# A change to a kernel

A Trainium2 kernel in raw Bass. Each change is traced through the code before it is run; then its result is given, and at the end why.

## The inputs

From the reference program:

~~~python
D_MODEL = 1024
BATCH = 1
SEQ = 256
DEPTH = 1
EPS = 1e-6
NEG = -1e30
A_HEADS = 8
A_KV_HEADS = 2
A_HEAD_DIM = 64
WINDOW = 128
BLOCK = 128
N_BUCKETS = 32
MAX_DISTANCE = 128
B_HEADS = 8
Q_LORA = 384
KV_LORA = 256
NOPE_DIM = 64
ROPE_DIM = 32
V_DIM = 64
ROPE_THETA = 10000.0
A_WIDTH = A_HEADS * A_HEAD_DIM
B_WIDTH = B_HEADS * V_DIM
MIX_WIDTH = A_WIDTH + B_WIDTH
IN_SPLITS = (A_WIDTH, A_KV_HEADS * A_HEAD_DIM, A_KV_HEADS * A_HEAD_DIM, Q_LORA, KV_LORA, ROPE_DIM)
IN_WIDTH = sum(IN_SPLITS)
N_EXPERTS = 16
EXPERT_FF = 1024
CAPACITY_FACTOR = 2
DEPTH_2 = 2
N_MIXERS = 2
S5_GROUP = 16
S5_GROUPS = D_MODEL // S5_GROUP
S5_STATE = 64
S5_CHUNK = 128
DT_MIN = 1e-3
DT_MAX = 1e-1
FOX_HEADS = 16
FOX_HEAD_DIM = D_MODEL // FOX_HEADS
Q_BLOCK = 128
FGATE_B_LO = 2.0
FGATE_B_HI = 6.0
D_FF = 2816
CONV_W = 3
N_S5 = (DEPTH_2 + 1) // 2
N_FOX = DEPTH_2 // 2
_drawn_inputs = setup_inputs
def setup_inputs(seed=0):
    out = dict(first_inputs(seed))
    for name, value in second_inputs(seed + 1).items():
        if name != "x":
            out[name + "_2"] = value
    return out
def setup_inputs(seed=0):
    import zlib
    import numpy as np
    out = dict(_drawn_inputs(seed))
    spreads = {}
    factors = {'a_sink': 8.0,
     'norm_g_2': 8.0,
     'ada_b_2': 5.599,
     's5_lam_re_2': 64.0,
     's5_lam_im_2': 64.0,
     's5_log_dt_2': 64.0,
     's5_b_re_2': 64.0,
     's5_b_im_2': 64.0,
     's5_c_re_2': 64.0,
     's5_c_im_2': 64.0,
     'ffn_conv_b_2': 8.0,
     'final_g_2': 32.78}
    for name, (base, spread) in spreads.items():
        noise = np.random.default_rng([zlib.crc32(name.encode()), seed]).standard_normal(out[name].shape)
        drawn = base * np.exp(spread * noise) if base else spread * noise
        out[name] = __import__('jax').numpy.asarray(drawn.astype(out[name].dtype))
    for name, factor in factors.items():
        out[name] = (out[name] * factor).astype(out[name].dtype)
    return out
~~~

## The kernel

This version passes the check below. Parts that the changes do not touch are left out, as marked.

~~~python
from contextlib import ExitStack
import concourse.bass as bass
import numpy as np
from concourse import mybir
F32 = mybir.dt.float32
I32 = mybir.dt.int32
F32R = mybir.dt.float32r
ALU = mybir.AluOpType
ACT = mybir.ActivationFunctionType
AX = mybir.AxisListType
ds = bass.ds
P = 128
D = 1024
T = 256
NT = T // P
NC = D // P
# ... lines 17 to 44 left out
SLOTS = 6
SLOT = 4096
# ... lines 47 to 80 left out
    half = BUCKETS // 2
# ... lines 82 to 96 left out
def weight_plan():
    order, slot_of, nth, before, high_slot = [], {}, {}, {}, {}
    uses, holds, at = [0] * SLOTS, [None] * SLOTS, 0
    def load(name, n=1, times=1, apart=False, to=None):
# ... lines 101 to 103 left out
        for i in range(first, first + n):
            order.append((name, i))
            slot_of[name, i], nth[name, i], before[name, i] = at, uses[at], [holds[at]]
# ... lines 107 to 109 left out
            if apart:
                high_slot[name, i] = at
# ... lines 112 to 129 left out
    uses[slot_of["expert", SLOTS - 1]] -= 1
# ... lines 131 to 140 left out
    load("fox", 1, apart=True, to=4)
    load("fox", 1, apart=True, to=2)
    for first in (0, 4, 2, 0):
        load("fox", 1, apart=True, to=first)
    load("fox", 1, apart=True, to=4)
    load("fox", 1, apart=True, to=2)
    load("up1", 2, NF // 2, to=0)
    load("down1", 2, NF // 2, to=4)
    return order, slot_of, nth, before, high_slot
def released(name, i):
# ... lines 151 to 155 left out
        return "qkv_mm", 4 * (i + 1)
    if name == "w_o":
        return "wo_mm", 2 * (i + 1)
    if name == "expert":
        return "expert_mm", SLOTS * (NE - 1) + i + 1
# ... lines 161 to 171 stand in the diff
    order, slot_of, nth_of, before, high_slot = weight_plan()
    line_dram = nc.dram_tensor("bias_line", [AH, BANK], F32).ap()
    gate_dram = nc.dram_tensor("forget_sums", [FH, T], F32).ap()
    with ExitStack() as ctx:
# ... lines 176 to 178 left out
        def S(name):
            if name not in sems:
                sems[name] = ctx.enter_context(nc.semaphore(name))
            return sems[name]
        ps = ctx.enter_context(nc.psum_tensor("ps", [P, 8, BANK], F32))
        with nc.sbuf_tensor("ring", [P, SLOTS, SLOT], F32) as ring:
            pass
        ringr = sb("ring_parts", [P, SLOTS, SLOT], F32R)
        X = sb("X", [P, NT, D])
        with nc.sbuf_tensor("XH", [P, 2 * NT * D], F32) as XH:
            pass
        XHr = sb("XH_parts", [P, 2 * NT * D], F32R)
        XN = XH[:, 0:NT * D].rearrange("p (t n) -> p t n", t=NT)
        XNr = XHr[:, 0:NT * D].rearrange("p (c t) -> p c t", c=NC)
        HT = XH[:, NT * D:2 * NT * D].rearrange("p (c t) -> p c t", c=NC)
# ... lines 194 to 207 left out
        warm = sb("warm", [P, 1])
        adaS = sb("adaS", [P, 2, BANK])
        WN = 21520
        with nc.sbuf_tensor("W", [P, WN], F32) as W:
            pass
        SPLIT = sb("W_parts", [P, WN], F32R)
        def carve(*sizes):
            at, parts = 0, []
            for n in sizes:
                parts.append(W[:, at:at + n])
# ... lines 218 to 233 left out
        ident = K("ident")
# ... lines 235 to 298 left out
        uT_ = W[:, at:at + NC * T]
        at += NC * T
        Bst_ = W[:, at:at + 2 * 1024]
        at += 2 * 1024
        Cst_ = W[:, at:at + 2 * 1024]
        at += 2 * 1024
        S5_LOW = at
        Kx_ = W[:, at:at + 2 * SL * P]
        at += 2 * SL * P
        xs_ = W[:, at:at + 2 * 8 * (TJ + 1)]
        at += 2 * 8 * (TJ + 1)
        dt_ = W[:, at:at + 2 * T].rearrange("p (b t) -> p b t", b=2)
# ... lines 311 to 322 left out
        GBs = E_[:, 0:D]
# ... lines 324 to 329 left out
        dh, dl = (split_part(at + i * 2 * D, 2 * D, "p (b n) -> p b n", b=2) for i in range(2))
        at += 4 * D
# ... lines 332 to 335 left out
        sl = XNf[:, 1028:1028 + 2 * T].rearrange("p (b t) -> p b t", b=2)
        fg = kc[:, CONST["mask"][0]:CONST["mask"][0] + D]
        def low_at(at):
            return split_part(at, NC * T, "p (c t) -> p c t", c=NC)
        s5l, yl, y2h, y2l = low_at(S5_LOW), low_at(5 * D), low_at(0), low_at(2 * D)
# ... lines 341 to 347 stand in the diff
        kTl = split_part(17216, AKV * T, "p (h t) -> p h t", h=AKV)
        kTf = W[:, 17728:17728 + AKV * T].rearrange("p (h t) -> p h t", h=AKV)
        antiR = SPLIT[:, 18240:18240 + P]
        Lh = split_part(18368, AH * 384, "p (h j) -> p h j", h=AH)
        xgh = SPLIT[:, 2 * D:2 * D + NT * D]
        xgl = SPLIT[:, 4 * D:4 * D + NT * D]
        GallR = SPLIT[:, 6 * D:6 * D + NT * BANK].rearrange("p (t n) -> p t n", t=NT)
        (GBx, fqT_, fkT_, fv_, nf_, ft_, PT2_) = carve(D, NC * T, NC * T, NT * D, FH * 384, 4 * T, 2 * BANK)
# ... lines 356 to 364 left out
        APART = [("s5", i) for i in range(6)] + [("fox", i) for i in range(8)]
        def apart_high(act, n):
            name = APART[n]
            act.wait_ge(filled_sem[slot_of[name]], filled_at(*name))
            act.activation(ringr[:, high_slot[name], :], ring[:, slot_of[name], :], ACT.Copy
                           ).then_inc(S("w_high"), 1)
        def apart_low(eng, n, half):
            name = APART[n]
            a = slice(half * SLOT // 2, (half + 1) * SLOT // 2)
            eng.wait_ge(S("w_high"), n + 1)
            eng.tensor_tensor(ringr[:, slot_of[name], a], ring[:, slot_of[name], a],
                              ringr[:, high_slot[name], a].bitcast(F32), ALU.subtract
                              ).then_inc(S("w_low"), 1)
        def w_in_part(i, half):
            raw, high, w = slot_of["w_in", i], high_slot["w_in", i], Z_COLS[i][1]
            a = slice(half * NC * w // 2, (half + 1) * NC * w // 2)
            return ring[:, raw, a], ringr[:, raw, a], ringr[:, high, a]
        def w_in_high(copy, i, half, wait):
            if half == 0:
                wait(filled_sem[high_slot["w_in", i]], 16)
            else:
                wait(filled_sem[slot_of["w_in", i]], filled_at("w_in", i))
            raw, _, high = w_in_part(i, half)
            copy(high, raw).then_inc(S("w_in_high"), 1)
        def w_in_low(v, i, half):
            v.wait_ge(S("w_in_high"), 2 * i + half + 1)
            raw, low, high = w_in_part(i, half)
            v.tensor_tensor(low, raw, high.bitcast(F32), ALU.subtract).then_inc(S("w_in_low"), 1)
        filled_sem = [S(f"slot{i}_filled") for i in range(SLOTS)]
        N_PARAMS = 6
        IDENT = CONST["ident"][1]
# ... lines 396 to 403 left out
        class Chain:
            def __init__(self, eng, name):
                self.eng, self.sem, self.n, self.i, self.per, self.m = eng, S(name), 0, None, 0, 0
            def __call__(self, ins):
                ins.then_inc(self.sem, 1)
                if self.i is None:
                    self.n += 1
                    self.eng.wait_ge(self.sem, self.n)
                else:
                    self.m += 1
                    self.eng.wait_ge(self.sem, self.i * self.per + (self.n + self.m))
            def mark(self, ins):
                ins.then_inc(self.sem, 1)
# ... lines 417 to 421 left out
            def wait(self, value):
                self.eng.wait_ge(self.sem, value)
# ... lines 424 to 431 left out
        def _(sp):
            for t in range(NT):
                sp.dma_start(X[:, t, :], x[0, t * P:(t + 1) * P, :]).then_inc(S(f"x{t}_loaded"), 16)
            def begin(name, i):
                for past in before[name, i]:
                    if past:
                        sem, value = released(*past)
                        sp.wait_ge(S(sem), value)
# ... lines 440 to 447 left out
            def ffn_tiles(k, i, first):
                for b in range(2):
                    for name, n, src, parts in ((f"up{k}", 2048, (up0, up1)[k], ("up_low",)),
# ... lines 451 to 453 left out
                        else:
                            s = slot_of[name, b]
# ... lines 456 to 458 left out
            for name, i in order:
                if name == "w_in":
                    a, n = Z_COLS[i]
                    s, half = begin(name, i), NC * n // 2
                    sp.dma_start(ring[:, s, 0:half], w_in[:, NC * a:NC * a + half]).then_inc(filled_sem[high_slot[name, i]], 16)
# ... lines 464 to 491 left out
                elif name == "fox":
# ... lines 493 to 497 left out
            for t in range(NT):
                sp.wait_ge(S("final"), t + 1)
                sp.dma_start(out[0, t * P:(t + 1) * P, :], XN[:, t, :]).then_inc(S("out_written"), 16)
            sp.wait_ge(S("out_written"), 16 * NT)
        @block.tensor
        def _(pe):
            def filled(name, i, more=0):
                s = slot_of[name, i]
                pe.wait_ge(filled_sem[s], filled_at(name, i, more))
                return ring[:, s, :]
# ... lines 508 to 524 stand in the diff
                    if c % 2:
                        last.then_inc(S("xn_turned"), 1)
            def ht_ready(k):
                pe.wait_ge(S("ht_act"), k + 1)
                pe.wait_ge(S("ht_dve"), k + 1)
            def first_ready(k):
                pe.wait_ge(S("ht_act"), k + 1)
                pe.wait_ge(S("ht_low0"), SPLIT_TURNS.index(k) + 1)
            def second_ready(k):
                pe.wait_ge(S("ht_dve"), k + 1)
            def ada_product(n):
# ... lines 536 to 542 left out
                for c in range(NC):
                    j = c % 4
                    last = mm(ps[32 * j:32 * j + 32, 7, :], silz[:, c, STEPS - 1 - m:STEPS + 31 - m], w[:, c, :],
                              m == 0 and c < 4, m == STEPS - 1 and c >= 4, tile_position=(0, 32 * j))
                last.then_inc(S("ada_mm"), 1)
            def ada_turn(layer):
                pe.wait_ge(S("ada_copied"), layer + 1)
                for k in range(4):
                    last = mm(ps[:, 7, STEPS * k:STEPS * k + STEPS], adaS[:, layer % 2, k * P:k * P + P],
                              K("sel4")[:, 0:STEPS], True, True)
                last.then_inc(S("ada_turned"), 1)
            def part_ready(name, i, half):
                if name == "w_o":
                    pe.wait_ge(S("wo_low"), 2 * i + half + 1)
                else:
                    pe.wait_ge(S("w_low"), 2 * APART.index((name, i)) + half + 1)
            def parts(name, i):
                part_ready(name, i, 0)
                return [ringr[:, s, :].rearrange("p (c n) -> p c n", c=NC) for s in (high_slot[name, i],
                                                                                     slot_of[name, i])]
            def rows_by_parts(name, i, lh, ll, banks, sem, turned=None, by_pairs=None):
                wh, wl = parts(name, i)
                quarters = [(t, c) for c in (0, 4) for t in range(NT)] if turned is not None else [(0, 0), (0, 4),
                                                                                                   (1, 0), (1, 4)]
                for n, (t, c0) in enumerate(quarters):
                    if c0 and not any(c for _, c in quarters[:n]):
                        part_ready(name, i, 1)
                        if turned is not None:
                            second_ready(turned)
                    for c in range(c0, c0 + 4):
                        if by_pairs and t == 0 and c % 2 == 0:
                            pe.wait_ge(S(by_pairs), c // 2 + 1)
                        for j, (l, w) in enumerate(((lh, wh), (ll, wh), (lh, wl))):
                            last = mm(ps[:, banks[t], :], l[:, c, t * P:t * P + P], w[:, c, :], c + j == 0,
                                      c == NC - 1 and j == 2)
                    if c0:
                        last.then_inc(S(sem), 1)
            def features(name, i, rh, rl, banks, sem, second_half=None, turned=None):
                wh, wl = parts(name, i)
                for n, (f, c0) in enumerate(((0, 0), (2, 0), (0, 4), (2, 4), (1, 0), (1, 4), (3, 0), (3, 4))):
# ... lines 583 to 592 left out
                    if f % 2 and c0:
                        last.then_inc(S(sem), 1)
# ... lines 595 to 602 left out
            for n, (_, w) in enumerate(Z_COLS):
                wh, wl = (ringr[:, x_, 0:NC * w].rearrange("p (c n) -> p c n", c=NC)
# ... lines 605 to 709 left out
            def outputs(g):
                u, t, half, n = half_unit(g // 2)
                pe.wait_ge(S("pt_copied"), g + 1)
                if g % 4 == 0 and u:
                    pe.wait_ge(S("o_copied"), u)
# ... lines 715 to 729 left out
            def attention(first, between):
                scores(first)
                scores(first + 1)
                for s in range(first, first + 8):
                    turn_probs(2 * s)
                    turn_probs(2 * s + 1)
                    if s < first + 6:
                        scores(s + 2)
                    between(s)
                    outputs(2 * s)
                    outputs(2 * s + 1)
# ... lines 741 to 786 left out
            def expert(i, b):
# ... lines 788 to 819 left out
                for s_, (src, sem) in enumerate(((Gs, "g_copied"), (Us, "u_copied"))):
                    pe.wait_ge(S(sem), at(1, 1))
# ... lines 822 to 915 left out
            def ffn(k, turned):
                turn(turned)
                for b in range(4, 8):
                    mm(ps[:, b, :], zb[0:1, 0:P], zb[0:1, :], True, False)
                def up(i, b, first=False):
                    pe.wait_ge(S("up_low"), i * 2 + (NF * k + b + 1))
                    for a in range(2):
                        for c in range(NC):
                            if first and a == 0 and c == NC // 2:
                                second_ready(turned)
                            for j, (w, h) in enumerate(((uh, HTh), (ul, HTh), (uh, HTl))):
                                last = mm(ps[:, b, a * T:a * T + T], w[:, b, a, c * P:c * P + P], h[:, c, :],
                                          c + j == 0, c == NC - 1 and j == 2)
                    last.then_inc(S("up_mm"), 1)
                def down(i, b, closing=False):
                    pe.wait_ge(S("down_low"), i * 2 + (NF * k + b + 1))
                    pe.wait_ge(S("g_ready"), i * 2 + (NF * k + b + 1))
                    for n in range(2):
                        for t in range(NT):
                            for g, w in ((gh, dh), (gl, dh), (gh, dl)):
                                last = mm(ps[:, 4 + 2 * n + t, :], g[:, b, t * P:t * P + P],
                                          w[:, b, BANK * n:BANK * n + BANK], False, False)
                            if closing and n + t < 2:
                                closed(4 + 2 * n + t)
                    last.then_inc(S("down_mm"), 1)
                    if closing:
                        closed(7)
                def closed(b):
                    mm(ps[:, b, :], zb[0:1, 0:P], zb[0:1, :], False, True).then_inc(S("ffn_mm"), 1)
                first_ready(turned)
                up(0, 0, True)
                gate_rows(2 * k + 1, (2, 3))
                with pe.Fori(0, NF // 2 - 1) as i:
                    up(i, 1)
                    down(i, 0)
                    up(i + 1, 0)
                    down(i, 1)
                up(NF // 2 - 1, 1)
                down(NF // 2 - 1, 0)
                down(NF // 2 - 1, 1, True)
            ffn(0, 4)
            turn(5)
            first_ready(5)
            for i in range(2):
                features("fox", i, XNr, foxl, (2 * i, 2 * i + 1), "fox_mm", turned=None if i else 5)
            for i in range(2):
                features("fox", 2 + i, XNr, foxl, (4 + 2 * i, 5 + 2 * i), "fox_mm")
            pe.wait_ge(S("fk_copied"), 1)
            for c in range(NC):
                last = mm(ps[0:FH, 4, 0:T], wf[:, c, :], HT[:, c, :], c == 0, c == NC - 1)
            last.then_inc(S("f_mm"), 1)
            pe.wait_ge(S("fq_copied"), 4)
            rows_by_parts("fox", 4, XNr, foxl, (0, 1), "fox_mm")
            pe.wait_ge(S("F_parts"), 2)
            pe.wait_ge(S("fk_copied"), 4)
            for t in range(NT):
                last = pe.transpose(ps[:, 5, t * FH:t * FH + FH], ft[0:FH, 0, t * P:t * P + P],
                                    K("ident")[0:FH, 0:FH])
            last.then_inc(S("f_mm"), 1)
            gate_rows(2, (6, 7))
# ... lines 976 to 987 stand in the diff
            act.dma_start(kc[:, 0:IDENT], cons[:, 0:IDENT]).then_inc(S("ident_loaded"), 16)
            act.dma_start(pc[:, :], cols).then_inc(S("cols_loaded"), 16)
            act.dma_start(kc[:, IDENT:], cons[:, IDENT:]).then_inc(S("params"), 16)
            act.dma_start(pr[:, :], rows.partition_broadcast(P)).then_inc(S("params"), 16)
# ... lines 992 to 995 left out
            def root(k, before, value, scaled=True):
                own(act.activation(warm[:, :], ident[:, 0:1], ACT.Sqrt))
                act.wait_ge(S(before), value)
                act.activation(XN[:, 1, :], X[:, 1, :], ACT.Square, accum_out=ss[:, 1:2]
# ... lines 1000 to 1002 left out
                if scaled:
                    act.wait_ge(S("rs_ready"), k + 1)
                    for half, done in ((0, "xn_first1"), (1, "xn_normed1")):
                        a = slice(half * BANK, half * BANK + BANK)
                        act.activation(XN[:, 1, a], X[:, 1, a], ACT.Copy, scale=rs[:, 1:2]).then_inc(S(done), 1)
            def features_in(k, scale, bias, split=None):
                for c in range(4):
                    act.wait_ge(S("xn_turned"), 4 * k + c // 2 + 1)
                    last = act.activation(HT[:, c, :], ps[:, c // 2, (c % 2) * T:(c % 2) * T + T],
                                          ACT.Identity if bias else ACT.Copy,
                                          **({"bias": bias(c)} if bias else {}), scale=scale(c) if scale else 1.0)
                if split:
                    own(last)
                    act.wait_ge(S("xn_turned"), 4 * k + 4)
                    last = act.activation(split[0][:, 0:4, :], HT[:, 0:4, :], ACT.Copy)
                last.then_inc(S("ht_act"), 1)
                if split:
                    act.wait_ge(S("ht_wide"), SPLIT_TURNS.index(k) + 1)
                    act.activation(split[0][:, 4:8, :], HT[:, 4:8, :], ACT.Copy).then_inc(S("ht_high"), 1)
            def ada_copy(layer):
                act.wait_ge(S("ada_mm"), STEPS * (layer + 1))
                act.activation(adaS[:, layer % 2, :], ps[:, 7, :], ACT.Copy).then_inc(S("ada_copied"), 1)
            def ada_keep(layer):
                act.wait_ge(S("ada_turned"), layer + 1)
                act.activation(modraw[:, layer, :].rearrange("p (m k) -> p k m", k=4),
                               ps[:, 7, 0:4 * STEPS].rearrange("p (k m) -> p k m", k=4), ACT.Copy
                               ).then_inc(S("ada_kept"), 1)
            def wo_high(i, half):
                raw, high = slot_of["w_o", i], high_slot["w_o", i]
                a = slice(half * SLOT // 2, (half + 1) * SLOT // 2)
                act.wait_ge(filled_sem[raw], filled_at("w_o", i))
                act.activation(ringr[:, high, a], ring[:, raw, a], ACT.Copy).then_inc(S("wo_high"), 1)
            def exponentials(s):
# ... lines 1036 to 1040 left out
                for h in range(4 * (s % 2), 4 * (s % 2) + 4):
                    src = score(h, n) if u < 4 else Pex[:, h, 0:n]
                    act.activation(Pex[:, h, 0:n], src, ACT.Exp, bias=ngm[:, u, h:h + 1], scale=scale,
                                   accum_out=den[:, u, h:h + 1]).then_inc(S("exp_done"), 1)
                if u < 2 and s % 2:
                    act.activation(snk[:, u, :], snk[:, u, :], ACT.Exp).then_inc(S("sink_exp"), 1)
# ... lines 1047 to 1052 left out
            for n in (1, 2):
                for half in range(2):
                    w_in_high(lambda o, i: act.activation(o, i, ACT.Copy), n, half, act.wait_ge)
            for n, (a, w) in enumerate(Z_COLS):
# ... lines 1057 to 1059 left out
                for t in range(NT):
                    act.wait_ge(S("z_mm"), 2 * n + t + 1)
                    act.activation(z[:, t, a:a + w], ps[:, 2 * n + t, 0:w], ACT.Copy).then_inc(S("z_copied"), 1)
                if n == 0:
                    act.wait_ge(S("line_mm"), 1)
                    act.activation(lineS[:, 0:LINE], ps[0:AH, 6, 0:LINE], ACT.Copy).then_inc(S("line_copied"), 1)
# ... lines 1066 to 1082 left out
            for g in range(8):
# ... lines 1084 to 1088 left out
                if g < 4:
                    act.activation(qb[:, t, 384 * n:384 * n + 384], ps[:, g, 0:384],
                                   ACT.Copy).then_inc(S("qkv_copied"), 1)
                else:
                    act.activation(kv[:, t, BANK * n:BANK * n + BANK], ps[:, (4, 5, 6, 0)[g - 4], :],
                                   ACT.Copy).then_inc(S("qkv_copied"), 1)
# ... lines 1095 to 1125 left out
            act.activation(xgh, XNf, ACT.Copy).then_inc(S("rows_high"), 1)
# ... lines 1127 to 1135 left out
            def gathered(half):
                for c in range(NC):
                    act.wait_ge(S("xe_mm"), half * NC + (c | 1) + 1)
                    act.activation(xeA[:, c, half * T:half * T + T], ps[:, 4 + c // 2, (c % 2) * T:(c % 2) * T + T],
                                   ACT.Copy, scale=C("ln2", c)).then_inc(S("xe_copied"), 1)
            gathered(0)
            def expert(i, b):
# ... lines 1143 to 1149 left out
                act.activation(Gs.rearrange("p (b n) -> p b n", b=2), ps[:, 0:2, :],
                               ACT.Copy).then_inc(S("g_copied"), 1)
                act.wait_ge(S("sct_mm"), at(1, 1))
                act.activation(ScT[:, :], ps[:, 7, 0:T], ACT.Copy).then_inc(S("sct_copied"), 1)
# ... lines 1154 to 1156 left out
                act.activation(Ys[:, 0:BANK], ps[:, 5, :], ACT.Copy).then_inc(S("y0_copied"), 1)
# ... lines 1158 to 1203 left out
            for ct in range(NC):
# ... lines 1205 to 1216 left out
                if ct == 4:
                    act.wait_ge(S("y_copied"), 4)
                    act.activation(XNr[:, 0:4, :], HT[:, 0:4, :], ACT.Copy).then_inc(S("y_high"), 1)
# ... lines 1220 to 1222 left out
            act.activation(XNr[:, 4:8, :], HT[:, 4:8, :], ACT.Copy).then_inc(S("y_high"), 1)
            apart_high(act, 4)
            act.wait_ge(S("gate_mm"), 1)
            act.activation(GBs.rearrange("p (b n) -> p b n", b=2), ps[:, 6:8, :], ACT.Copy
# ... lines 1227 to 1231 left out
            apart_high(act, 5)
            def ffn(k, turned, layer, roots):
                def up_high(i, b, first=False):
                    name = f"up{k}"
                    act.wait_ge(filled_sem[slot_of[name, b]], filled_at(name, b, i))
                    if not first:
                        act.wait_ge(S("up_mm"), i * 2 + (NF * k + b - 1))
                    act.activation(uh[:, b], ring[:, slot_of[name, b], 0:2048].rearrange("p (a n) -> p a n", a=2),
                                   ACT.Copy).then_inc(S("up_high"), 1)
                def down_high(i, b, first=False):
                    name = f"down{k}"
                    act.wait_ge(filled_sem[slot_of[name, b]], filled_at(name, b, i))
                    if not first:
                        act.wait_ge(S("down_mm"), i * 2 + (NF * k + b - 1))
                    act.activation(dh[:, b, :], ring[:, slot_of[name, b], 0:D], ACT.Copy
                                   ).then_inc(S("down_high"), 1)
                root(roots, "x_gated", roots - 2)
                up_high(0, 0, True)
                features_in(turned, lambda c: gsc[:, layer, c:c + 1], lambda c: mod[:, layer, c:c + 1],
                            (HTh, HTl))
                up_high(0, 1, True)
                down_high(0, 0, True)
                act.wait_ge(S("gate_mm"), layer + 1)
                act.activation(GB.rearrange("p (b n) -> p b n", b=2), ps[:, 2:4, :], ACT.Copy
                               ).then_inc(S("gate_copied"), 1)
                def tiles(i, ups, first=False, ahead=None):
                    for b in range(2):
                        act.wait_ge(S("up_mm"), i * 2 + (NF * k + b + 1))
                        act.activation(apd[:, b, 2:2 + T], ps[:, b, 0:T], ACT.Copy).then_inc(S("a_copied"), 1)
                        act.wait_ge(S("conv_done"), i * 2 + (NF * k + b + 1))
                        act.activation(sl[:, b, :], cv[:, b, :], ACT.Silu).then_inc(S("conv_silu"), 1)
                        if ups:
                            up_high(i + 1, b)
                        if b == 0:
                            down_high(i, 1, first)
                            if ahead is not None:
                                apart_high(act, ahead)
                        elif ups:
                            down_high(i + 1, 0)
                tiles(0, True, True)
                with act.Fori(1, NF // 2 - 1) as i:
                    tiles(i, True)
                tiles(NF // 2 - 1, False, ahead=None if k else 6)
            ffn(0, 4, 1, 3)
            root(4, "x_gated", 2)
            features_in(5, lambda c: gsc[:, 2, c:c + 1], lambda c: mod[:, 2, c:c + 1], (XNr, foxl))
            apart_high(act, 7)
            for j in range(4):
                act.wait_ge(S("fox_mm"), j + 1)
                act.activation(fqT[:, 2 * j:2 * j + 2, :], ps[:, j, :].rearrange("p (c t) -> p c t", c=2),
                               ACT.Copy, scale=float(FD) ** -0.5).then_inc(S("fq_copied"), 1)
# ... lines 1283 to 1288 stand in the diff
            act.wait_ge(S("F_parts"), 2)
            act.dma_start(gate_dram, ft[0:FH, 1, :]).then_inc(S("nF_written"), 16)
# ... lines 1291 to 1314 stand in the diff
            own = Chain(pool, "pool_own")
            tt = pool.tensor_tensor
            for half in range(2):
                w_in_high(pool.tensor_copy, 0, half, pool.wait_ge)
            pool.wait_ge(S("s5a"), 2)
            def pairs(x):
                return x.rearrange("p (a q) -> p a q", q=4).unsqueeze(3)
            def squared(fc, fs, nc_, ns_):
# ... lines 1323 to 1325 left out
                own(tt(b, a, b, ALU.subtract))
# ... lines 1327 to 1330 left out
            def doubled(m):
                bc, bs = (pairs(rot[k]).to_broadcast([P, NC, 4, m]) for k in (2, 3))
                lo, hi = slice(0, m), slice(m, 2 * m)
# ... lines 1334 to 1336 left out
                own(tt(Ec[:, :, :, hi], Ec[:, :, :, hi], t1, ALU.subtract))
# ... lines 1338 to 1347 left out
            for n in range(2, 5):
# ... lines 1349 to 1352 left out
                own(tt(PW[:, 0, n, :], a, b, ALU.subtract))
# ... lines 1354 to 1360 left out
            tt(xgl, XNf, xgh.bitcast(F32), ALU.subtract).then_inc(S("rows_low"), 1)
            pool.wait_ge(S("b_loaded"), 16)
            pool.wait_ge(S("ck_ready"), 1)
            def table(ct):
                r = slice(4 * ct, 4 * ct + 4)
# ... lines 1366 to 1424 left out
        def _(v):
            own = Chain(v, "dve_own")
            tt, ts, stt = v.tensor_tensor, v.tensor_scalar, v.scalar_tensor_tensor
            def norm(k):
# ... lines 1429 to 1432 left out
                ts(ss[:, :], ss[:, :], 1.0 / D, EPS, ALU.mult, ALU.add).then_inc(S("var_ready"), 1)
# ... lines 1434 to 1436 left out
            def normed(k):
                for half, done in ((0, "xn_first"), (1, "xn_normed")):
                    a = slice(half * BANK, half * BANK + BANK)
                    ts(XN[:, 0, a], X[:, 0, a], rs[:, 0:1], None, ALU.mult).then_inc(S(done), 1)
            def features_in(k, scale, bias, split=None, amid=None):
                for c in range(4, 8):
                    v.wait_ge(S("xn_turned"), 4 * k + c // 2 + 1)
                    src = ps[:, c // 2, (c % 2) * T:(c % 2) * T + T]
                    if scale is None:
                        last = v.tensor_copy(HT[:, c, :], src)
                    elif bias is None:
                        last = ts(HT[:, c, :], src, scale(c), None, ALU.mult)
                    else:
                        last = ts(HT[:, c, :], src, scale(c), bias(c), ALU.mult, ALU.add)
                if split:
                    last.then_inc(S("ht_wide"), 1)
                    high, low = split
                    v.wait_ge(S("ht_act"), k + 1)
                    tt(low[:, 0:4, :], HT[:, 0:4, :], high[:, 0:4, :].bitcast(F32), ALU.subtract
                       ).then_inc(S("ht_low0"), 1)
                    if k == 0:
                        w_in_low(v, 0, 0)
                    if amid:
                        apart_low(v, *amid)
                    v.wait_ge(S("ht_high"), SPLIT_TURNS.index(k) + 1)
                    last = tt(low[:, 4:8, :], HT[:, 4:8, :], high[:, 4:8, :].bitcast(F32), ALU.subtract)
                last.then_inc(S("ht_dve"), 1)
# ... lines 1464 to 1619 left out
            def normalized(u):
# ... lines 1621 to 1627 left out
                tt(XN[:, t, BANK * half:BANK * half + BANK].rearrange("p (h d) -> p h d", h=8),
                   ps[:, 6, :].rearrange("p (h d) -> p h d", h=8), bcast(rin[:, u, :], [P, 8, 64]),
                   ALU.mult).then_inc(S("o_copied"), 1)
            def attention(first, between):
                maxima(first)
                maxima(first + 1)
                for s in range(first, first + 8):
                    probs_copied(2 * s)
                    probs_copied(2 * s + 1)
                    if s < first + 6:
                        maxima(s + 2)
                    if s % 2:
                        normalized(s // 2)
                    between(s)
# ... lines 1642 to 1648 left out
            def squares_between(s):
                if s % 2:
                    u, t, half, _ = half_unit(s)
                    v.wait_ge(S("o_copied"), u + 1)
# ... lines 1653 to 1660 left out
            for half in range(2):
# ... lines 1662 to 1664 left out
                last.then_inc(S(("xn_first", "xn_normed")[half]), 1)
# ... lines 1666 to 1731 left out
            features_in(2, lambda c: C("ln2", c), None)
# ... lines 1733 to 1764 left out
            def expert(i, b):
# ... lines 1766 to 1776 left out
                v.tensor_copy(Ys[:, BANK:D], ps[:, 6, :]).then_inc(S("y1_copied"), 1)
# ... lines 1778 to 1784 left out
                for k in range(4):
                    v.wait_ge(S("scatter_mm"), at(4, k + 1))
                    xs_part = X[:, k % 2, BANK * (k // 2):BANK * (k // 2) + BANK]
                    tt(xs_part, xs_part, ps[:, k, :], ALU.add).then_inc(S("x_added"), 1)
            with v.Fori(0, NE // 2) as i:
# ... lines 1790 to 1799 stand in the diff
                last.then_inc(S("x_gated"), 1)
                gated[0] += 1
                v.wait_ge(S("x_gated"), gated[0])
            v.wait_ge(S("x_added"), 4 * NE + 4)
            norm(2)
            normed(3)
            apart_low(v, 0, 0)
            features_in(3, lambda c: gsc[:, 0, c:c + 1], lambda c: mod[:, 0, c:c + 1], (XNr, s5l), (0, 1))
            for half in range(2):
                apart_low(v, 1, half)
# ... lines 1810 to 1817 left out
            def driven(ct):
# ... lines 1819 to 1821 left out
                return own.mark(tt(tb[:, 1, :], flat[:, 0, 1], flat[:, 1, 0], ALU.subtract))
            def y_low(j):
                v.wait_ge(S("y_high"), j + 1)
                a = slice(4 * j, 4 * j + 4)
                tt(yl[:, a, :], HT[:, a, :], XNr[:, a, :].bitcast(F32), ALU.subtract).then_inc(S("y_low"), 1)
            rotate_in(0)
            ready = driven(0)
            for ct in range(NC):
# ... lines 1830 to 1838 left out
                for s, turn in enumerate(turns(ct)):
                    last = tt(to[:, s], g, turn, ALU.mult)
# ... lines 1841 to 1843 left out
                tt(xst[:, b, :, 0, 1:TJ + 1], to[:, 0, 0], to[:, 1, 1], ALU.subtract)
                tt(xst[:, b, :, 1, 1:TJ + 1], to[:, 0, 1], to[:, 1, 0], ALU.add).then_inc(S("rot_out"), 1)
                if ct in (4, 5):
                    apart_low(v, 2, ct - 4)
# ... lines 1848 to 1854 left out
            for half in range(2):
                apart_low(v, 3, half)
            for j in range(4):
                v.wait_ge(S("glu_sig"), j + 1)
                a = slice(2 * j, 2 * j + 2)
# ... lines 1860 to 1870 left out
            def ffn(k, turned, layer, roots):
                norm(roots)
                normed(turned)
                def up_low(i, b):
                    v.wait_ge(S("up_high"), i * 2 + (NF * k + b + 1))
                    tt(ul[:, b, :, :], ring[:, slot_of[f"up{k}", b], 0:2 * D].rearrange("p (a n) -> p a n", a=2),
                       uh[:, b, :, :].bitcast(F32), ALU.subtract).then_inc(S("up_low"), 1)
                def down_low(i, b):
                    v.wait_ge(S("down_high"), i * 2 + (NF * k + b + 1))
                    tt(dl[:, b, :], ring[:, slot_of[f"down{k}", b], 0:D], dh[:, b, :].bitcast(F32),
                       ALU.subtract).then_inc(S("down_low"), 1)
                up_low(0, 0)
                features_in(turned, lambda c: gsc[:, layer, c:c + 1], lambda c: mod[:, layer, c:c + 1],
# ... lines 1884 to 1888 left out
                def tiles(i, ups, ahead=None):
                    for b in range(2):
# ... lines 1891 to 1901 left out
                        tt(gl[:, b, :], sl[:, b, :], gh[:, b, :].bitcast(F32), ALU.subtract
# ... lines 1903 to 1905 left out
                        if b == 0:
                            down_low(i, 1)
                            if ahead is not None:
                                for half in range(2):
                                    apart_low(v, ahead, half)
# ... lines 1911 to 1918 left out
                add_gated(GB, (4, 5, 6, 7), "ffn_mm", 4 * k)
            ffn(0, 4, 1, 3)
            norm(4)
            normed(5)
            features_in(5, lambda c: gsc[:, 2, c:c + 1], lambda c: mod[:, 2, c:c + 1], (XNr, foxl))
            for n in (7, 8, 9):
                for half in range(2):
                    apart_low(v, n, half)
            for j in range(4):
                if j == 2:
                    for half in range(2):
                        apart_low(v, 10, half)
                v.wait_ge(S("fox_mm"), 5 + j)
# ... lines 1932 to 1934 left out
            f0, f1, f2, f3 = (ft[0:FH, i, :] for i in range(4))
            own(ts(f0, ps[0:FH, 4, 0:T], C("bf")[0:FH], None, ALU.add))
            stt(f1, f0, -1.0, f0, ALU.mult, ALU.max).then_inc(S("F_parts"), 1)
            v.memset(f3, 1.0)
            v.wait_ge(S("f_log"), 1)
# ... lines 1940 to 1947 stand in the diff
            for h in range(0, FH, 8):
                src = nF[:, h:h + 8, :]
                tt(nf[:, h:h + 8, 0:T], src, K("mask").unsqueeze(1).to_broadcast([P, 8, T]), ALU.add)
# ... lines 1951 to 1966 stand in the diff
                stt(XN[:, t, :], X[:, t, :], rs[:, t:t + 1], fg, ALU.mult, ALU.mult).then_inc(S("final"), 1)
_OUTS = [((1, T, D), "float32")]
def kernel(**inputs):
    import concourse.bacc as bacc
# ... lines 1971 to 2004 left out
    arrays = {
# ... lines 2006 to 2008 left out
        "wrt": tiles(a["w_router"][0]), "wff": tiles(a["fox_w_in_2"][0][:, 3 * D:]),
# ... lines 2010 to 2015 left out
        "fox_in": blocks(a["fox_w_in_2"][:, :, 0:3 * D]), "fox_out": blocks(a["fox_w_out_2"]),
        "up0": ups[0], "dn0": a["ffn_w_down_2"][0].reshape(NF, P, D),
        "up1": ups[1], "dn1": a["ffn_w_down_2"][1].reshape(NF, P, D), "final_g": a["final_g_2"],
# ... lines 2019 to 2029 left out
~~~

## The check

Each version is built for the chip and then run in the instruction-level simulator with its race detector on. The run must end, and the outputs must be finite and agree with the reference within bounds. A version can fail by a data race, a semaphore race, a deadlock, NaN or inf, wrong values, a read of memory that it has not written, or a refusal by the build. The simulator fills memory that was never written with NaN and refuses most reads of bytes that still belong to an earlier tile. The race detector takes semaphore waits and drains, with what follows from them, as order. Queue order serves between TensorE's matmuls and transposes, except in the row-tile case below; on another engine it does not order a compute instruction's write after an earlier compute instruction's read, whatever the distance. It also counts as data races, when nothing orders them, two engines on one PSUM bank and 32-partition quadrant, reads included; two matmuls from different row tiles of one tiling mode into one bank and quadrant; and two Pool instructions in which different Q7 cores both read or both write the same 16 partitions, the cores being counted from each operand's start partition. A wait on an engine's compute instruction covers its earlier compute instructions. Most reads of SBUF or PSUM bytes last written under another tensor's name are refused, padding included.

## Change 1, to the kernel above

~~~diff
--- before.py
+++ after.py
@@ -161,11 +161,11 @@
     if name == "s5":
         return ("u_mm", "glu_mm", "s5out_mm")[i // 2], 2 * (i % 2 + 1)
     if name == "fox":
-        return ("fox_mm", 2 * (i + 1)) if i < 6 else ("foxout_mm", 2 * (i - 5))
+        return ("fox_mm", 2 * (i + 1)) if i < 6 else ("foxout_mm", i - 3)
     k = int(name[-1])
     return name[:-1] + "_mm", NF * k + NF - 1 + i
 ADA_FIRST = 12
-SPLIT_TURNS = (0, 1, 3, 4, 5, 6, 7)
+SPLIT_TURNS = (0, 1, 3, 4, 5, 6)
 ADA_AT = [((2 * c,), (2 * c + 1,)) for c in range(6)] + [((12,), ()), ((), ())]
 def build(nc, x, cons, cols, rows, relb, wrt, wff, bf16z, w_in, w_qb, w_kvb, w_o, w_gate, w_up, w_down, ada_w,
           s5_in, s5_glu, s5_out, braw, craw, fox_in, fox_out, up0, dn0, up1, dn1, final_g, out):
@@ -341,7 +341,9 @@
         foxl = low_at(19456)
         nF = W[:, 15360:15360 + FH * T].rearrange("p (h j) -> p h j", h=FH)
         hl, wol = low_at(17216), low_at(0)
-        oh = low_at(D)
+        oh = low_at(15360)
+        oT = W[:, 17408:17408 + NC * T].rearrange("p (c t) -> p c t", c=NC)
+        O_BANKS = (7, 7, 0, 1)
         qTa = split_part(6464, AH * T, "p (h t) -> p h t", h=AH)
         kTa = split_part(8512, AKV * T, "p (h t) -> p h t", h=AKV)
         Ll = split_part(13120, AH * 384, "p (h j) -> p h j", h=AH)
@@ -508,17 +510,14 @@
             def mm(o, l, r, a, z_, **kw):
                 return pe.matmul(o, l, r, start=a, stop=z_, skip_group_check=True, **kw)
             def turn(k):
-                if k == 6:
-                    pe.wait_ge(S("o_copied"), 8)
-                else:
-                    pe.wait_ge(S("xn_first"), k + 1 - (k > 6))
-                    if k != 1:
-                        pe.wait_ge(S("xn_first1"), {0: 1, 7: 6}.get(k, k))
+                pe.wait_ge(S("xn_first"), k + 1)
+                if k != 1:
+                    pe.wait_ge(S("xn_first1"), max(1, k))
                 for c in range(NC):
-                    if c == NC // 2 and k != 6:
-                        pe.wait_ge(S("xn_normed"), k + 1 - (k > 6))
+                    if c == NC // 2:
+                        pe.wait_ge(S("xn_normed"), k + 1)
                         if k != 1:
-                            pe.wait_ge(S("xn_normed1"), {0: 1, 7: 6}.get(k, k))
+                            pe.wait_ge(S("xn_normed1"), max(1, k))
                     for t in range(NT):
                         last = pe.transpose(ps[:, c // 2, (c % 2) * T + t * P:(c % 2) * T + t * P + P],
                                             XN[:, t, c * P:c * P + P], ident)
@@ -976,12 +975,40 @@
             rows_by_parts("fox", 5, XNr, foxl, (2, 3), "fox_mm")
             pe.wait_ge(S("fv_copied"), 4)
             pe.wait_ge(S("gate_copied"), 3)
-            attention(8, lambda s: None)
-            turn(6)
-            first_ready(6)
-            for i in range(2):
-                rows_by_parts("fox", 6 + i, oh, foxl, (4 + 2 * i, 5 + 2 * i), "foxout_mm", turned=None if i else 6)
-            ffn(1, 7)
+            def turn_heads(r):
+                pe.wait_ge(S("o_copied"), 5 + r)
+                if r == 1:
+                    pe.wait_ge(S("o_high"), 1)
+                for c in range(4):
+                    last = pe.transpose(ps[:, O_BANKS[r], c * P:c * P + P],
+                                        XN[:, r // 2, (4 * (r % 2) + c) * P:(4 * (r % 2) + c) * P + P], ident)
+                last.then_inc(S("o_turned"), 1)
+            def project(n, t, bank, r):
+                pe.wait_ge(S("w_low"), 2 * (12 + n) + 2)
+                pe.wait_ge(S("o_low"), 2 * t + r + 1)
+                wh, wl = (ringr[:, s, :].rearrange("p (c n) -> p c n", c=NC)
+                          for s in (high_slot["fox", 6 + n], slot_of["fox", 6 + n]))
+                for c in range(4 * r, 4 * r + 4):
+                    for j, (l, w) in enumerate(((oh, wh), (foxl, wh), (oh, wl))):
+                        last = mm(ps[:, bank, :], l[:, c, t * P:t * P + P], w[:, c, :], c + j == 0,
+                                  c == NC - 1 and j == 2)
+                if r:
+                    last.then_inc(S("foxout_mm"), 1)
+            def out_between(s):
+                if s in (10, 12):
+                    turn_heads(s // 2 - 5)
+                if s in (13, 14):
+                    project(0, 0, 7, s - 13)
+                if s == 15:
+                    turn_heads(2)
+            attention(8, out_between)
+            project(1, 0, 2, 0)
+            turn_heads(3)
+            project(1, 0, 2, 1)
+            for r in range(2):
+                for n in range(2):
+                    project(n, 1, 4 + n, r)
+            ffn(1, 6)
         @block.scalar
         def _(act):
             own = Chain(act, "act_own")
@@ -1283,6 +1310,7 @@
                 if j % 2:
                     apart_high(act, 8 + j // 2)
             apart_high(act, 10)
+            apart_high(act, 11)
             act.wait_ge(S("F_parts"), 1)
             own(act.activation(ft[0:FH, 2, :], ft[0:FH, 1, :], ACT.Exp, scale=-1.0))
             act.activation(ft[0:FH, 2, :], ft[0:FH, 2, :], ACT.Ln, bias=1.0).then_inc(S("f_log"), 1)
@@ -1291,24 +1319,32 @@
             act.wait_ge(S("nF_written"), 16)
             act.dma_start(nF[:, :, :], bass.AP(gate_dram.tensor, 0, [[0, P], [T, FH], [1, T]])
                           ).then_inc(S("nF_spread"), 16)
-            apart_high(act, 11)
+            apart_high(act, 12)
             for j in range(4):
                 act.wait_ge(S("fox_mm"), 9 + j)
                 n, t = j // 2, j % 2
                 act.activation(fv[:, t, BANK * n:BANK * n + BANK], ps[:, j, :], ACT.Copy
                                ).then_inc(S("fv_copied"), 1)
-                if j % 2:
-                    apart_high(act, 12 + j // 2)
                 if j == 1:
                     act.wait_ge(S("gate_mm"), 3)
                     act.activation(GBx.rearrange("p (b n) -> p b n", b=2), ps[:, 6:8, :], ACT.Copy
                                    ).then_inc(S("gate_copied"), 1)
+                    apart_high(act, 13)
+                    own(act.activation(warm[:, :], ident[:, 0:1], ACT.Exp))
+            def heads_in(r):
+                act.wait_ge(S("o_turned"), r + 1)
+                c, t = slice(4 * (r % 2), 4 * (r % 2) + 4), slice(r // 2 * P, r // 2 * P + P)
+                own(act.activation(oT[:, c, t], ps[:, O_BANKS[r], :].rearrange("p (c t) -> p c t", c=4), ACT.Copy))
+                act.activation(oh[:, c, t], oT[:, c, t], ACT.Copy).then_inc(S("o_high"), 1)
             for s in range(8, 16):
                 exponentials(s)
-            features_in(6, None, None, (oh, foxl))
+                if s in (12, 14):
+                    heads_in(s // 2 - 6)
+            heads_in(2)
+            heads_in(3)
             act.wait_ge(S("scores_mm"), 16)
             act.dma_start(fg, final_g.partition_broadcast(P)).then_inc(S("fg_loaded"), 16)
-            ffn(1, 7, 3, 5)
+            ffn(1, 6, 3, 5)
             root(6, "x_gated", 4, False)
         @block.gpsimd
         def _(pool):
@@ -1790,10 +1826,10 @@
                 for b in range(2):
                     expert(i, b)
             gated = [0]
-            def add_gated(gb, banks, sem, value):
+            def add_gated(gb, banks, sem, value, by_rows=False):
                 for i, b in enumerate(banks):
                     v.wait_ge(S(sem), value + i + 1)
-                    n, t = i // 2, i % 2
+                    n, t = (i % 2, i // 2) if by_rows else (i // 2, i % 2)
                     cols_ = slice(BANK * n, BANK * n + BANK)
                     own(tt(XN[:, t, cols_], ps[:, b, :], gb[:, cols_], ALU.mult))
                     last = tt(X[:, t, cols_], X[:, t, cols_], XN[:, t, cols_], ALU.add)
@@ -1940,8 +1976,9 @@
             own(stt(f1, f0, 0.0, f2, ALU.min, ALU.subtract))
             own(v.tensor_tensor_scan(f0, f3, f1, 0.0, ALU.mult, ALU.add))
             ts(f1, f0, -1.0, None, ALU.mult).then_inc(S("F_parts"), 1)
-            for half in range(2):
-                apart_low(v, 11, half)
+            for n in (11, 12):
+                for half in range(2):
+                    apart_low(v, n, half)
             v.wait_ge(S("f_mm"), 2)
             own(v.tensor_copy(Fc[:, :, :], ps[:, 5, 0:NT * FH].rearrange("p (t h) -> p t h", t=NT)))
             v.wait_ge(S("nF_spread"), 16)
@@ -1951,16 +1988,21 @@
                 tt(nf[:, h:h + 8, T:T + P], src[:, :, 0:P],
                    K("mask")[:, P:T].unsqueeze(1).to_broadcast([P, 8, P]), ALU.add).then_inc(S("nf_ready"), 1)
             for half in range(2):
-                apart_low(v, 12, half)
+                apart_low(v, 13, half)
             v.wait_ge(S("nf_ready"), 2)
-            attention(8, lambda s: None)
-            for half in range(2):
-                apart_low(v, 13, half)
-            v.wait_ge(S("o_copied"), 8)
-            features_in(6, None, None, (oh, foxl))
+            def heads_low(r):
+                v.wait_ge(S("o_high"), r + 1)
+                c, t = slice(4 * (r % 2), 4 * (r % 2) + 4), slice(r // 2 * P, r // 2 * P + P)
+                tt(foxl[:, c, t], oT[:, c, t], oh[:, c, t].bitcast(F32), ALU.subtract).then_inc(S("o_low"), 1)
+            def low_between(s):
+                if s in (11, 13):
+                    heads_low(s // 2 - 5)
+            attention(8, low_between)
+            heads_low(2)
+            heads_low(3)
             v.wait_ge(S("gate_copied"), 3)
-            add_gated(GBx, (4, 5, 6, 7), "foxout_mm", 0)
-            ffn(1, 7, 3, 5)
+            add_gated(GBx, (7, 2, 4, 5), "foxout_mm", 0, True)
+            ffn(1, 6, 3, 5)
             norm(6)
             v.wait_ge(S("fg_loaded"), 16)
             for t in range(NT):
~~~

### Trace

1. Hunks in order.
 - `released`: fox 6 and 7 now release at `foxout_mm` 3 and 4. `SPLIT_TURNS` loses 7.
 - Buffers: `oh` moves to W offset 15360, `oT` is new at 17408, and `O_BANKS` is (7, 7, 0, 1).
 - `turn`: the case k == 6 goes, and its waits become k + 1 and max(1, k).
 - TensorE: `turn_heads`, `project` and `out_between` replace `turn(6)` with two `rows_by_parts`. Banks 7, 0, 1, 2, 4, 5 and semaphores `o_turned`, `o_high`, `o_low`, `foxout_mm` are used.
 - ScalarE: `apart_high` 11, 12 and 13 move, and `heads_in` is added.
 - VectorE: `add_gated` gains `by_rows`, `apart_low` 11 to 13 move, and `heads_low` is added. The last FFN becomes `ffn(1, 6)`.

2. Do the ring slots still release correctly? Fox 6 sits in the pair placed `to=4`, fox 7 in the pair `to=2`, and `down1` follows fox 6. `foxout_mm` rises at `if r:` only: project(0,0,r=1) gives 1, project(1,0,r=1) gives 2, and in the last loop at r=1, n=0 gives 3 and n=1 gives 4. Fox 6 is last read by the third, and i - 3 = 3. Fox 7 gives 4. This agrees.

3. Can the moved splits deadlock? `APART` has s5 at 0 to 5 and fox at 6 to 13. ScalarE now issues 8, 9, 10, 11, then 12, then 13. Fox 5 follows fox 2 (`fox_mm` 6), fox 6 follows fox 3 (`fox_mm` 8), and fox 7 follows fox 4 (`fox_mm` 10). ScalarE reaches 11 and 12 after its `fq` copies, and 13 after waiting for `fox_mm` 9 + 1 = 10. `gate_mm` 3 comes from `gate_rows(2, (6, 7))`, which stands ahead of `rows_by_parts("fox", 5)`. VectorE takes lows 11, 12, 13 in that order, and 13 precedes attention, so `w_low` reaches 28. project(1) asks for 2 * 13 + 2 = 28. No cycle appears.

4. SBUF space: the carve sums to 1024 + 2048 + 2048 + 2048 + 6144 + 1024 + 1024 = 15360. `oh` covers 15360 to 17407, `oT` 17408 to 19455, and `foxl` 19456 to 21503, under WN = 21520. `nF` used 15360 to 19455. Its readers on VectorE end at `nf_ready` 2 ahead of attention, and `heads_in(0)` follows `o_turned` 1, which follows `o_copied` 5, a later VectorE increment. `oT` is written and read through W, and `oh` through `SPLIT`, so the names match.

5. The FFN counts: `turn(6)` asks `xn_first` 7 and `xn_first1` 6, the same numbers the removed mapping gave for k = 7. `SPLIT_TURNS.index(6)` + 1 = 6, one fewer than before, as one splitting turn is gone. `xn_turned` 4 * 6 + 4 likewise fits one turn fewer.

6. Does the unit order match `turn_heads`? It takes t = r // 2 and half = r % 2 for unit 4 + r. The body of `half_unit` is left out, so this stays undecided.

7. Banks 0, 1 and 2: scores(14) and scores(15) are the last score writes. VectorE reads them in maxima(14) at s = 12 and maxima(15) at s = 13, both before `normalized(6)`. turn_heads(2) waits for `o_copied` 7, which that call increments. A wait on it covers those VectorE reads, and for u ≥ 4 ScalarE reads `Pex` and not PSUM. Banks 4 and 5 are written after `outputs(31)`, which waits for all `pt_copied`. The score and transpose bank numbers themselves are left out.

8. Bank 7, first trip: turn_heads(0) at s = 10 follows `gate_copied` 3, the last ScalarE read of banks 6 and 7. turn_heads(1) at s = 12 writes bank 7 again and waits `if r == 1: pe.wait_ge(S("o_high"), 1)`. `heads_in(0)` reads the bank in an `own` copy and then increments `o_high`, so this reuse is ordered.

9. Bank 7, second reuse: is the product ordered after ScalarE has read what turn_heads(1) left? At s = 13 TensorE runs project(0, 0, 7, 0). Its waits are `w_low` 2 * 12 + 2 = 26 and `o_low` 2 * 0 + 0 + 1 = 1. `o_low` 1 comes from `heads_low(0)`, run by VectorE in between(11) after `o_high` 1. That covers only `heads_in(0)`.

10. The read in question is `heads_in(1)`. ScalarE runs it at `if s in (12, 14)`, with 14 // 2 - 6 = 1, hence after exponentials(14). Its copy reads `ps[:, O_BANKS[1], :]`, bank 7, and only the next instruction increments `o_high` to 2. `o_low` 2 comes from `heads_low(1)` in between(13), and TensorE first asks for it in project(0, 0, 7, 1), at s = 14.

11. Could another wait cover it? Before between(13) TensorE does turn_probs(26) and turn_probs(27), which need the probabilities of s = 13, and no scores(15) is skipped, since 13 < 14. scores(15) needs its bank pair free, a matter of VectorE's maxima(13). outputs(24) and outputs(25) waited for `pt_copied` 26, from VectorE's trip s = 12, ahead of between(13). ScalarE's requirement up to that point is exponentials(13); neither exponentials(14) nor the copy after it is implied. outputs(26) comes after the product. Some turn_probs waits are left out, but its use of s = 13 data gives no edge from `heads_in(1)`.

12. Consequence: the first matmul of project(0, 0, 7, 0) has start true at c + j == 0 and overwrites columns 0 to 511 of bank 7 on all partitions, while ScalarE's read of the same bank is pending or running. The Trainium skill's PSUM page says a TensorE write and a ScalarE read on one bank and quadrant at once is a collision, and that ordering must come from semaphores. TensorE queue order helps its own two writes only. If the product lands first, ScalarE would also copy partial sums as heads, which would be wrong values, yet the missing order is present on any schedule.

13. Remaining places: `add_gated` by rows with banks (7, 2, 4, 5) gives (t, n) = (0,0), (0,1), (1,0), (1,1), matching the `foxout_mm` order. The final products read `oh` after `o_low` 3 and 4, which follow `o_high`. These close.

14. Weighing: no deadlock, space fault or unwritten read follows from the printed lines. The bank 7 overwrite at s = 13 against `heads_in(1)` has no ordering wait. The forecast is that the race detector reports a data race on PSUM bank 7, ahead of any comparison of values.

Verdict before the run: it fails with a data race (chance of passing: 6 in 100).

### Result

The version failed with a data race.

~~~text
PsumBankConflict: PSUM bank conflict (core 0): Activation READ(ps) and the earlier PE WRITE(ps) both use PSUM bank 7, partitions 0-31, and nothing orders them: the earlier instruction is PE instruction #5138 and engine Activation is only synchronized with PE instructions through #5109.
Prior Instruction I-3874 :  PE Matmult out=[dt.float32@ps_set+3584:[[4096, 128], [1, 512]]] in=[dt.float32r@ring_parts_set+17408:[[24576, 128], [1, 512]], dt.float32r@W_parts_set+15872:[[21520, 128], [1, 128]]] start_tensor_calc=False stop_tensor_calc=False tile_size=(128, 128) tile_position=(0, 0) 
Current Instruction I-5051 : ACT Activation wait:S[o_turned]>=2 out=[dt.float32@W_set+18432:[[21520, 128], [256, 4], [1, 128]]] in=[dt.float32@ps_set+3584:[[4096, 128], [1, 512]], 0, 1, 0] func=ActivationFunctionType.Copy  update:S[act_own]++1
~~~

## Trying a fix

Steps 9 to 12 found this. I-5051 is the `own` copy of `heads_in(1)` (W 18432 is `oT` at c = 4); PE #5138 is I-3874, `project(0, 0, 7, 0)` at c = 2 (W_parts 15872). TensorE needs `o_high` 2 before that product's first matmul.

~~~diff
--- before.py
+++ after.py
@@ -998,4 +998,6 @@
                 if s in (10, 12):
                     turn_heads(s // 2 - 5)
+                if s == 13:
+                    pe.wait_ge(S("o_high"), 2)
                 if s in (13, 14):
                     project(0, 0, 7, s - 13)
~~~

`o_high` reaches 2 only after the copy of bank 7 has completed, so the overwrite is ordered. The new risk is deadlock: `heads_in(1)` needs `o_turned` 2 and `exponentials(14)`, fed by scores(14) and maxima(14) of trip 12. None needs `outputs(26)`, so likely no cycle forms. Banks 0, 1 and 2 are reused after `o_copied` 7. The left-out bodies of `half_unit` and `exponentials` leave some doubt. Chance of passing: 84 in 100.

The patched version passed the check.

The run confirms that `o_high` 2 ahead of the first product orders bank 7's reuse, and that the forecast's guess of no cycle through left-out lines held. The patched version was not run on a chip. The patch cures the fault. TensorE now holds at s = 13, `outputs(26)` and `outputs(27)` included, until `heads_in(1)` is done. The wait could equally stand in `project`, for n = 0 and r = 0.

## Why change 1 failed

The rule is that the accesses of two engines to one bank and quadrant must be ordered through semaphores, directly or by way of other waits; it comes from the check and from the Trainium skill's PSUM page, which measured collisions as an error with mostly wrong reads. A product landing first would also destroy the turned heads, so results on a chip can be wrong too. Before the change, `turn(6)` filled banks 0 to 3 and the products went to banks 4 to 7.

The trace in hindsight. The forecast before the first run was right, by the reported cause. Steps 9 and 10 decided it. One slip, in step 1: "`apart_low` 11 to 13 move"; on VectorE 11 keeps its place, and only 12 and 13 move. The offsets, `o_low` values 1 to 4, `foxout_mm` 3 and 4, and `w_low` 26 and 28 recount correctly. Steps 6, 7 and 11 left `half_unit`, the score banks and some turn_probs waits open because those lines are left out. The message settles that none of the unseen waits ordered this pair, and the pass of the patched version settles the unit order and banks for the simulator only. No second fault showed.

To carry over. When one PSUM bank is reused, check that each new first write is ordered, directly or by way of other waits, after the other engine's last read of the latest contents, at the trip where the write runs. The readiness of the write's own operands gives that order only where it follows from that read.
